# A change to a kernel

A Trainium2 kernel in raw Bass. Each change is traced through the code before it is run; then its result is given, and at the end why.

## The inputs

From the reference program:

~~~python
D_MODEL = 2048
BATCH = 1
SEQ = 256
DEPTH = 1
MIX_WIDTH = D_MODEL
HEAD_DIM = 128
DELTA_WIDTH = MIX_WIDTH // 2
N_DELTA_HEADS = DELTA_WIDTH // HEAD_DIM
DILATED_WIDTH = MIX_WIDTH - DELTA_WIDTH
N_DILATED_HEADS = DILATED_WIDTH // HEAD_DIM
DILATION_PAIRS = ((128, 1), (512, 4), (2048, 16))
N_BRANCH = 3
ATTN_BLOCK = 128
DELTA_CHUNK = 64
SHORT_CONV_WIDTH = 5
FFN_CONV_WIDTH = 3
D_FF = 5632
ROPE_THETA = 500000.0
ROT_DIM = HEAD_DIM // 4
NORM_EPS = 1e-6
NEG_INF = -1e30
PROJ_WIDTH = 4 * DELTA_WIDTH + 4 * N_DELTA_HEADS + 3 * N_BRANCH * DILATED_WIDTH
CTX_LEN = 256
GRID_W = 64
W_BRANCH = D_MODEL // 2
NA_HEADS = 16
NA_HEAD_DIM = W_BRANCH // NA_HEADS
NA_WIN_H = 8
NA_WIN_W = 16
POOL_WINDOWS = (2, 4, 8, 16)
POOL_GROUPS = len(POOL_WINDOWS)
POOL_GROUP_DIM = W_BRANCH // POOL_GROUPS
RWKV_HEAD_DIM = 64
RWKV_HEADS = W_BRANCH // RWKV_HEAD_DIM
RWKV_LORA = 64
RMS_EPS = 1e-6
LNX_EPS = 64e-5
NEG_INF_2 = -1e30
D_IN = int(sum(IN_SIZES))
def setup_inputs(seed=0):
    out = dict(first_inputs(seed))
    for name, value in second_inputs(seed + 1).items():
        if name != "x":
            out[name + "_2"] = value
    return out
def setup_inputs(seed=0):
    import zlib
    import numpy as np
    out = dict(_drawn_inputs(seed))
    spreads = {}
    factors = {'norm_mix_w': 3.861,
     'delta_norm_w': 6.03,
     'norm_ffn_w': 3.936,
     'norm_final_w': 2.72,
     'norm_g_2': 3.874,
     'b_mod_2': 3.989,
     'na_rpb_2': 200.0,
     'pool_scale_2': 17.894,
     'rw_w2_2': 8.0,
     'rw_k_k_2': 38.0,
     'rw_k_a_2': 4.713,
     'rw_lnx_g_2': 64.0,
     'rw_lnx_b_2': 200.0}
    for name, (base, spread) in spreads.items():
        noise = np.random.default_rng([zlib.crc32(name.encode()), seed]).standard_normal(out[name].shape)
        drawn = base * np.exp(spread * noise) if base else spread * noise
        out[name] = jnp.asarray(drawn.astype(out[name].dtype))
    for name, factor in factors.items():
        out[name] = (out[name] * factor).astype(out[name].dtype)
    return out
~~~

## The kernel

This version passes the check below. Parts that the changes do not touch are left out, as marked.

~~~python
import concourse.bass as bass
from concourse import mybir
import numpy as np
F32 = mybir.dt.float32
FR = mybir.dt.float32r
I32 = mybir.dt.int32
ACT = mybir.ActivationFunctionType
ALU = mybir.AluOpType
AX = mybir.AxisListType
P = 128
D = 2048
KT = D // P
T = 256
TT = T // P
HEADS = 8
# ... lines 16 to 18 left out
EPS = 1e-6
NEG = -1e30
NBR = 3
# ... lines 22 to 25 left out
WT = 8
class Chain:
    def __init__(self, eng, sem):
        self.eng, self.sem, self.n, self.it, self.per = eng, sem, 0, None, 0
    def enter(self, it, per):
        self.it, self.per, self.base = it, per, self.n
# ... lines 32 to 34 left out
        self.it = None
# ... lines 36 to 48 left out
def at(p, add=0, div=1, mul=1):
    k, it, per = p
    v = (k // div + add) * mul
    return v if it is None else it * (per // div * mul) + v
# ... lines 53 to 100 left out
        lo, hi = np.maximum(t - win // 2, 0), np.minimum(t + win // 2, T)
# ... lines 102 to 113 left out
def program(nc, a, out):
    base = -(-nc.sbuf_base // 64) * 64
    sems, mem = {}, {}
    def S(name):
        if name not in sems:
            sems[name] = nc.alloc_semaphore(name)
        return sems[name]
    def place(name, kb, shape, dtype=F32):
        mem[name] = nc.alloc_sbuf_tensor_at(name, shape, dtype, offset=base + int(kb * 1024))
        return mem[name]
    cc, ncc = const_columns()
    ring = place("ring", 0, [P, 2, KT * P])
    w_hi = place("w_hi", 16, [P, 2, KT * P], FR)
    w_lo = place("w_lo", 32, [P, 2, KT * P], FR)
    x_hi = place("x_hi", 48, [P, KT, T], FR)
    x_lo = place("x_lo", 64, [P, KT, T], FR)
    consts = place("consts", 80, [P, ncc])
    small = place("small", 87.3125, [P, 1100])
    C = lambda name, j=0, n=P: consts[:, cc[name][0] + j * n:cc[name][0] + (j + 1) * n]
# ... lines 133 to 136 left out
    g_mix, g_ffn, g_fin = smalls(0, 16), smalls(16, 16), smalls(32, 16)
# ... lines 138 to 141 left out
    CUR = 470
# ... lines 143 to 154 left out
    mixed = place("mixed", W0 + 16, [P, KT, T])
    D0 = W0 + 32
    raw = place("raw", D0, [P, 12, T + 4])
    Sv = place("Sv", D0, [P, 3, 2, 4, P])
    qkv = place("qkv", D0 + 12.25, [P, 12, T])
    Oacc = place("Oacc", D0 + 12.25 + 8, [P, 4, T])
    zg = place("zg", D0 + 24.25, [P, 4, T])
# ... lines 162 to 171 left out
    sq = place("sq", I0, [P, KT, T])
    dinv = (NT, N_, A_, AT, B2, B2T, A4, XT, M_)
    PS = nc.alloc_psum_tensor("banks", [P, 8, 512], F32)
    banks = [PS[:, i, :] for i in range(8)]
# ... lines 176 to 180 left out
    first, n = {}, 0
    for name, per, trips in plan:
        first[name] = n
        n += per * trips
    total = n
    def act_split(act, p, w=KT * P):
        s = p[0] % 2
        act.wait_ge(S(f"panel_loaded{s}"), at(p, 1, 2, 16))
        act.wait_ge(S("panel_used"), at(p, 1))
        nc.scalar.copy(w_hi[:, s, 0:w], ring[:, s, 0:w]).then_inc(S("panel_hi"), 4)
    def dve_split(dve, p, w=KT * P):
        s = p[0] % 2
        dve.wait_ge(S("panel_hi"), at(p, 1, 1, 4))
        nc.vector.tensor_tensor(w_lo[:, s, 0:w], ring[:, s, 0:w], w_hi[:, s, 0:w].bitcast(F32),
                                ALU.subtract).then_inc(S("panel_split"), 1)
# ... lines 196 to 199 left out
    def project(pe, p, rhs, out_ap, tiles=KT):
        s = p[0] % 2
        pe.wait_ge(S("panel_split"), at(p, 3))
        pe.wait_ge(S("proj_read"), at(p, 1))
        for k in range(tiles):
            hi, lo = w_hi[:, s, k * P:(k + 1) * P], w_lo[:, s, k * P:(k + 1) * P]
            xh, xl = rhs(k)
            nc.tensor.matmul(out_ap, hi, xh, start=k == 0, stop=False)
            nc.tensor.matmul(out_ap, hi, xl, start=False, stop=False)
            last = nc.tensor.matmul(out_ap, lo, xh, start=False, stop=k == tiles - 1)
        last.then_inc(S("panel_used"), 1)
    def project2(pe, p, rhs, bank):
# ... lines 212 to 214 left out
        both = bank[:, :].rearrange("p (c t) -> p c t", c=2)
        for k in range(KT):
            hi, lo = w_hi[:, s, k * P:(k + 1) * P], w_lo[:, s, k * P:(k + 1) * P]
            xh, xl = rhs(k)
# ... lines 219 to 221 left out
        last.then_inc(S("panel_used"), 1)
    rhs_x = lambda k: (x_hi[:, k, :], x_lo[:, k, :])
    pbank = lambda p, n=T: banks[6 + p[0] % 2][:, 0:n]
    bars = {}
    def barrier(eng):
        bars[id(eng)] = bars.get(id(eng), 0) + 1
        eng.drain().then_inc(S("phase_done"), 1)
        eng.wait_ge(S("phase_done"), 4 * bars[id(eng)])
# ... lines 230 to 236 stand in the diff
    def norm_act(act, c, src):
        nc.scalar.activation(sq[:, :, :], src, ACT.Square).then_inc(S("sq_ready"), 1)
        act.wait_ge(S("var_ready"), c)
        nc.scalar.activation(rstd, rstd, ACT.Sqrt).then_inc(S("std_ready"), 1)
    rstd = mixed[:, 0, :]
    def norm_dve(dve, ch, c, src, dst):
        dve.wait_ge(S("ss_ready"), c)
        nc.vector.tensor_scalar(rstd, banks[0][:, 0:T], 1.0 / D, EPS, ALU.mult, ALU.add).then_inc(S("var_ready"), 1)
        dve.wait_ge(S("std_ready"), c)
# ... lines 246 to 261 stand in the diff
    def inv8(sg, k):
        return at((sg[0] * 8 + k, sg[1], sg[2] * 8))
# ... lines 264 to 373 left out
    def inv_pool(pool, sg, buf):
        NT, N_, A_, AT, B2, B2T, A4, XT, M_ = buf
        for h in range(2):
            pool.wait_ge(S("inv_act"), inv12(sg, 1 + h))
            nc.gpsimd.tensor_tensor(A_[:, h], N_[:, h], bc(C("block8")), ALU.mult).then_inc(S("inv_pool"), 1)
        for l in range(3):
            for h in range(2):
                if l:
# ... lines 382 to 402 stand in the diff
        act.wait_ge(S("gate_step"), 4)
        nc.scalar.activation(gtmp[:, :, 0:16], gtmp[:, :, 0:16], ACT.Ln, bias=1.0).then_inc(S("gate_step"), 1)
        nc.scalar.activation(alog, alog, ACT.Exp).then_inc(S("gate_step"), 1)
        nc.scalar.activation(beta[:, :, 0:16], banks[0][:, 0:TT * P].rearrange("p (t c) -> p t c", t=TT)[:, :, 16:32],
# ... lines 407 to 412 stand in the diff
        dt_b = dtb.rearrange("p (a c) -> p a c", a=1).to_broadcast([P, TT, 16])
        ga = gates_f[:, :, 0:16]
        ch(nc.vector.tensor_tensor(ga, cols[:, :, 0:16], dt_b, ALU.add))
        ch(nc.vector.tensor_scalar(gtmp[:, :, 0:16], ga, -1.0, None, ALU.mult))
        nc.vector.tensor_tensor(gtmp[:, :, 0:16], gtmp[:, :, 0:16], ga, ALU.min).then_inc(S("gate_step"), 1)
        ch(nc.vector.tensor_scalar(ga, ga, 0.0, None, ALU.max))
        dve.wait_ge(S("gate_step"), 7)
# ... lines 420 to 433 left out
            last = nc.tensor.matmul(banks[b][:, :], C("ones"), sq[:, 2 * b:2 * b + 2, :], start=True, stop=True)
# ... lines 435 to 511 left out
            last = nc.tensor.matmul(banks[b][:, :], C("ones"), sq[:, 2 * b:2 * b + 2, :], start=True, stop=True)
# ... lines 513 to 517 left out
    def delta_act(act, it, fill):
# ... lines 519 to 535 stand in the diff
        act.wait_ge(S("sums_ready"), n1(1, 1))
# ... lines 537 to 540 left out
        nc.scalar.activation(sq[:, 8:16, :], sq[:, 8:16, :], ACT.Sqrt).then_inc(S("qk_std"), 1)
# ... lines 542 to 548 left out
        for tau in range(2):
# ... lines 550 to 556 left out
            for d in range(2):
                ti = delta_tile(d, tau)
                act.wait_ge(S("xt_ready"), at((tau * 2 + d + 1, it, 4)))
                for j in range(4):
                    last = nc.scalar.activation(Kt[:, d, j, :], ktok[:, ti, j, :], ACT.Copy,
                                                scale=esum[:, 1, ti, d, j:j + 1])
                last.then_inc(S("kt_ready"), 1)
            for c in range(2):
                F(1)
                for d in range(2):
# ... lines 567 to 572 left out
                    for j in range(4):
                        last = nc.scalar.activation(Vn[rows, d, j, :], b4(2 + d)[rows, j, :], ACT.Copy,
                                                    scale=bcur[rows, ti, d, j:j + 1])
# ... lines 576 to 579 left out
        nc.scalar.activation(sq[:, 0:4, :], Oacc[:, :, :], ACT.Square).then_inc(S("o_sq"), 1)
        F(2)
        act.wait_ge(S("o_var"), n1(1, 1))
        nc.scalar.activation(sq[:, 4:8, :], sq[:, 4:8, :], ACT.Sqrt).then_inc(S("o_std"), 1)
        for _ in fill:
# ... lines 585 to 599 stand in the diff
                                                          ALU.mult, ALU.add)
# ... lines 601 to 702 left out
        for j in range(2):
            r = slice(4 + 2 * j, 6 + 2 * j)
            ch(nc.vector.reciprocal(sq[:, r, :], sq[:, r, :]))
# ... lines 706 to 711 stand in the diff
            pass
    def delta_pool(pool, it):
        for tau in range(2):
            for d in range(2):
                pool.wait_ge(S("nt_raw"), at((tau * 2 + d + 1, it, 4)))
                nc.gpsimd.tensor_tensor(NT[:, d], NT[:, d], bc(C("before", d)), ALU.mult).then_inc(S("nt_ready"), 1)
                nc.gpsimd.tensor_tensor(QKT[:, d], QKT[:, d], bc(C("upto", d)), ALU.mult).then_inc(S("qkt_ready"), 1)
            inv_pool(pool, (tau, it, 2), dinv)
    mask3 = place("mask3", D0, [P, TT, NBR, T])
# ... lines 721 to 724 left out
    PT = place("PT", D0 + 33, [P, NBR * TT, T])
    cosb = place("cosb", D0 + 39, [32, T])
    sinb = place("sinb", D0 + 40, [32, T])
    rot = place("rot", D0 + 41, [32, 2, T])
# ... lines 729 to 742 stand in the diff
        ch(nc.vector.tensor_copy(pos_n[:, :], nf[:, :]))
        ch(nc.vector.tensor_copy(nf[:, :], pos_n[:, :]))
# ... lines 745 to 751 left out
        ch(nc.vector.tensor_tensor(sin0[:, :], ang[:, :], nf[:, :], ALU.add))
# ... lines 753 to 759 stand in the diff
        nc.scalar.activation(cos0[:, :], cos0[:, :], ACT.Sin).then_inc(S("angles"), 1)
# ... lines 761 to 764 left out
    modS = (place("modS0", 118, [P, P]), place("modS2", D0 + 47, [P, P]))
    EV = (place("EV0", 120, [P, 4, T]), place("EV2", D0 + 43, [P, 4, T]))
    cond_in = place("cond_in", 204.5, [P, 2 * KT])
# ... lines 768 to 771 left out
    MODS = {n: m for m, n in enumerate(list(range(0, 17)) + list(range(18, 35)) + list(range(36, 50)))}
    LAST = HEADS - 1
    def mpanel(n):
        seg = 2 if n >= 36 else n // 18
        return (first[f"mix{seg}"] + n - MIX0[seg], None, 0)
    def part_index(n):
        b, kind = divmod(n % 9, 3)
# ... lines 779 to 785 stand in the diff
    def mix_store(sp, n):
        if n < 9 * LAST:
            sp.wait_ge(S("ev_ready"), n + 1)
            sp.dma_start(qkv_d[n // 9, :, part_index(n), :], EV[n // 36][:, n % 4, :]).then_inc(S(f"ev_stored{n % 4}"), 16)
    def mix_pe(pe, seg):
        for n in range(MIX0[seg], MIX0[seg + 1]):
            p = mpanel(n)
            s = p[0] % 2
            pe.wait_ge(S("panel_split"), at(p, 3))
            pe.wait_ge(S("proj_read"), at(p, 1))
            for q in range(4):
                if q == 0 and n in MODS:
# ... lines 798 to 806 left out
                    last.then_inc(S("mod_used"), 1)
                for k in range(4 * q, 4 * q + 4):
                    hi, lo = w_hi[:, s, k * P:(k + 1) * P], w_lo[:, s, k * P:(k + 1) * P]
                    xh, xl = rhs_x(k)
# ... lines 811 to 813 left out
                if q == 3:
                    last.then_inc(S("panel_used"), 1)
                if q == 2 and n > MIX0[seg] and n - 1 in MODS:
                    pe.wait_ge(S("mod_copied"), MODS[n - 1] + 1)
# ... lines 818 to 842 stand in the diff
    def mix_act(act, seg):
        for n in range(MIX0[seg], MIX0[seg + 1]):
            p = mpanel(n)
# ... lines 846 to 853 stand in the diff
                        act.wait_ge(S("mod_folded"), MODS[n - 1] + 1)
                        nc.scalar.copy(MOD[:, MODS[n - 1], :], banks[6 + s][:, 384:386]).then_inc(S("proj_read"), 1)
                    if q == 0:
                        act.wait_ge(S(f"panel_loaded{s}"), at(ahead(p, 1), 1, 2, 16))
                        act.wait_ge(S("panel_used"), at(p, 2))
# ... lines 859 to 865 stand in the diff
        for n in range(MIX0[seg], MIX0[seg + 1]):
            p = mpanel(n)
# ... lines 868 to 883 stand in the diff
            s = p[0] % 2
            if k0 == 0:
                pe.wait_ge(S("panel_split"), at(p, 3))
# ... lines 887 to 893 stand in the diff
            if k1 == KT:
                last.then_inc(S("panel_used"), 1)
    def dil_pe(pe, fill):
        F = filler(fill)
        for h in range(HEADS):
            u = h % 2
            if h == LAST:
                for _ in fill:
                    pass
                pe.wait_ge(S("proj_read"), at(mpanel(71), 3))
# ... lines 904 to 920 left out
            last.then_inc(S("scored"), 1)
            for b in range(NBR):
                for t in range(TT):
                    m = 2 * b + t
# ... lines 925 to 931 stand in the diff
                pe.wait_ge(S("p_ready"), 2 * h + q + 1)
                for m in range(2 * NBR):
                    o = b4(2 * q)[:, m, :] if m < 4 else b4(1)[:, 2 * q + m - 4, :]
                    last = nc.tensor.transpose(o, Sc[:, q, m * P:(m + 1) * P], C("ident"))
# ... lines 936 to 939 left out
            for m in range(2 * NBR):
                last = nc.tensor.matmul(banks[3][:, 0:T], VT[:, m // 2, m % 2, :], PT[:, m, :],
# ... lines 942 to 957 stand in the diff
            if h == LAST:
# ... lines 959 to 964 left out
            act.wait_ge(S("v_turned"), h + 1)
# ... lines 966 to 981 left out
        act.wait_ge(S("dil_out"), HEADS)
        whole_act(act, 2)
    def dil_dve(dve, ch, fill):
# ... lines 985 to 990 stand in the diff
            u = h % 2
# ... lines 992 to 1004 left out
            if h == LAST:
# ... lines 1006 to 1012 stand in the diff
                nc.vector.scalar_tensor_tensor(Sc[:, q, 0:512], banks[2 * q][:, :], QSCALE, mk[:, 0:512],
# ... lines 1014 to 1030 left out
            nc.vector.tensor_copy(mixed[:, HEADS + h, :], banks[3][:, 0:T]).then_inc(S("dil_out"), 1)
            F(2)
# ... lines 1033 to 1039 stand in the diff
                pool.wait_ge(S(f"ev_stored{r}"), 16 * ((9 * h + 8 - r) // 4 + 1))
            if h >= 2:
                pool.wait_ge(S("scored"), h - 1)
# ... lines 1043 to 1064 stand in the diff
    fcv = place("fcv", W0 + 108.25, [P, 2, 2, T])
    def up_pe(pe, it):
        for k in range(4):
            p = (first["up"] + k, it, 4)
            project(pe, p, rhs_x, pbank(p))
    def up_act(act, it):
# ... lines 1071 to 1079 stand in the diff
            act.wait_ge(S("up_prod"), at((j + 1, it, 2)))
            nc.scalar.copy(h_hi[:, bass.ds(it * 2 + j, 1), :], fcv[:, j, 0:1, :]).then_inc(S("up_hi"), 1)
    def up_dve(dve, ch, it):
# ... lines 1083 to 1088 stand in the diff
                ch(nc.vector.tensor_scalar(fcv[:, j, g, :], fraw[:, j, g, 0:T], w(0), None, ALU.mult))
                ch(nc.vector.scalar_tensor_tensor(fcv[:, j, g, :], fraw[:, j, g, 1:1 + T], w(1), fcv[:, j, g, :],
                                                  ALU.mult, ALU.add))
                nc.vector.scalar_tensor_tensor(fcv[:, j, g, :], fraw[:, j, g, 2:2 + T], w(2), fcv[:, j, g, :],
# ... lines 1093 to 1097 left out
            nc.vector.tensor_tensor(h_lo[:, bass.ds(it * 2 + j, 1), :], fcv[:, j, 0:1, :],
                                    h_hi[:, bass.ds(it * 2 + j, 1), :].bitcast(F32), ALU.subtract).then_inc(S("h_ready"), 1)
    NC8, NP22 = 8, 22
    def down_pe(pe, it):
        for g in range(NC8 * FT):
# ... lines 1103 to 1110 left out
            hi, lo = (w[:, s, (g % KT) * P:(g % KT + 1) * P] for w in (w_hi, w_lo))
# ... lines 1112 to 1125 left out
    def down_dve(dve, it):
        c = 0
        for k in range(NP22):
            tick(dve, dve_split, (first["down"] + k, it, NP22))
            while c < NC8 and (c + 1) * FT <= (k + 1) * KT:
                dve.wait_ge(S("down_ready"), at((c + 1, it, NC8)))
                xc = x[:, bass.ds(it * NC8 + c, 1), :]
# ... lines 1133 to 1144 left out
    xk_hi = place("xk_hi", 48, [P, 2, KT, T], FR)
    xk_lo = place("xk_lo", 108, [P, 2, KT, T], FR)
    xc = place("xc", 140, [P, KT, T])
    B24 = place("B24", 140, [P, 3 * WT, T])
# ... lines 1149 to 1155 stand in the diff
    def norm2_act(act, n, src, c, hi):
        if c:
            act.wait_ge(S("mod_split"), 1)
        nc.scalar.activation(sq2[:, :, :], src, ACT.Square).then_inc(S("sq_ready"), 1)
        act.wait_ge(S("var_ready"), n)
        nc.scalar.activation(rstd2[:, :], rstd2[:, :], ACT.Sqrt).then_inc(S("std_ready"), 1)
        if hi is not None:
            act.wait_ge(S("modulated"), c + 1)
            nc.scalar.copy(hi, sq2[:, :, :]).then_inc(S("mod_hi"), 1)
    def norm2_dve(dve, ch, n, src, c, hi, lo):
        dve.wait_ge(S("ss_ready"), n)
        nc.vector.tensor_scalar(rstd2[:, :], banks[0][:, 0:T], 1.0 / D, EPS, ALU.mult, ALU.add).then_inc(S("var_ready"), 1)
# ... lines 1168 to 1607 left out
        last = nc.vector.tensor_tensor(w_lo[:, s, c], ring[:, s, c], w_hi[:, s, c].bitcast(F32), ALU.subtract)
# ... lines 1609 to 1621 left out
            nc.vector.tensor_tensor(MG[:, :, :], wbank(p), g, ALU.mult).then_inc(S("proj_read"), 1)
        else:
            nc.vector.tensor_tensor(g, wbank(p), g, ALU.mult).then_inc(S("proj_read"), 1)
# ... lines 1625 to 2318 left out
            nc.vector.tensor_tensor(t, wbank(p), TG[:, op % 2], ALU.mult).then_inc(S("proj_read"), 1)
# ... lines 2320 to 2337 left out
    def last_pe(pe, it, k0=0):
# ... lines 2339 to 2346 left out
    def last_dve(dve, it, k0=0, more=True):
        for k in range(2):
            p = (first["wout2"] + k0 + k, it, 2)
            dve.wait_ge(S("panel_used"), at(p, 3))
            if it is None:
                xt, gate = x[:, k0 + k:k0 + k + 1, :], MOD[:, 2 * KT + k0 + k, 0:1]
            else:
                xt, gate = x[:, bass.ds(it * 2 + k, 1), :], MOD[:, bass.ds(it * 2 + (2 * KT + k), 1), 0:1].rearrange("p a c -> p (a c)")
            nc.vector.scalar_tensor_tensor(xt, pbank(p).rearrange("p (a t) -> p a t", a=1), gate, xt,
                                           ALU.mult, ALU.add).then_inc(S("proj_read"), 1)
            if more:
# ... lines 2358 to 2364 stand in the diff
        def load(p, panel, w=KT * P):
            s = p[0] % 2
            sp.wait_ge(S("panel_split"), at(p, 1))
# ... lines 2368 to 2375 stand in the diff
                    if c and 1 <= k <= 3:
                        mix_store(sp, 18 * c - 4 + k)
            elif name in ("mix0", "mix1", "mix2"):
                n0 = MIX0[int(name[-1])]
                for n in range(n0, n0 + per):
                    load(mpanel(n), a["w_dil"][n, :, :])
                    if n > n0 and n - 1 in MODS:
                        mod_load(sp, MODS[n - 1])
                    if n - 3 >= (n0 if name != "mix2" else 33):
# ... lines 2385 to 2391 stand in the diff
                    if n >= 4:
                        fill_store(sp, n - 4)
            elif name == "tail":
# ... lines 2395 to 2401 left out
            else:
                with sp.Fori(0, trips) as it:
                    for k in range(per):
                        load((first[name] + k, it, per), one_of(a[src[name]], it * per + k))
    @block.tensor
# ... lines 2407 to 2424 stand in the diff
        with pe.Fori(0, 2) as it:
            down_pe(pe, it)
        barrier(pe)
        norm_pe(pe, 3)
        barrier(pe)
        norm2_pe(pe, 0, 4)
        norm2_pe(pe, 1, 5)
        barrier(pe)
        with pe.Fori(0, 4) as it:
            na_pe(pe, it)
        barrier(pe)
        pe.wait_ge(S("tables_loaded"), 48)
        with pe.Fori(0, 4) as it:
            pool_pe(pe, it)
        barrier(pe)
# ... lines 2440 to 2446 stand in the diff
        with pe.Fori(0, 7) as it:
            last_pe(pe, it)
        last_pe(pe, None, 14)
        barrier(pe)
        norm2_pe(pe, 0, 6)
# ... lines 2452 to 2474 stand in the diff
        act.sem_inc(S("down_read"), 2)
        act.sem_inc(S("proj_read"), 2 * NP22)
        with act.Fori(0, 2) as it:
            down_act(act, it)
        barrier(act)
        norm_act(act, 3, x[:, :, :])
        barrier(act)
        norm2_act(act, 4, x[:, :, :], 0, xk_hi[:, 0])
        norm2_act(act, 5, xc[:, :, :], 1, xk_hi[:, 1])
        barrier(act)
# ... lines 2485 to 2493 left out
        barrier(act)
# ... lines 2495 to 2498 left out
        barrier(act)
        norm2_act(act, 6, x[:, :, :], 0, None)
    @block.vector
# ... lines 2502 to 2525 stand in the diff
            ch.enter(it, CHAIN["up"])
            up_dve(dve, ch, it)
            ch.leave(22)
        with dve.Fori(0, 2) as it:
# ... lines 2530 to 2536 stand in the diff
        dve.wait_ge(S("block2_loaded"), 48)
# ... lines 2538 to 2543 left out
        barrier(dve)
# ... lines 2545 to 2548 left out
        barrier(dve)
        with dve.Fori(0, 4) as it:
# ... lines 2551 to 2557 stand in the diff
        kv_dve(dve, ch)
        barrier(dve)
# ... lines 2560 to 2565 left out
        barrier(dve)
# ... lines 2567 to 2569 left out
    def _(pool):
# ... lines 2571 to 2584 stand in the diff
        pool.dma_start(xc[:, :, :], a["ctx"]).then_inc(S("block2_loaded"), 16)
        pool.dma_start(ctab, a["ctab"]).then_inc(S("block2_loaded"), 16)
        pool.wait_ge(S("block2_loaded"), 48)
        barrier(pool)
# ... lines 2589 to 2593 left out
        barrier(pool)
# ... lines 2595 to 2616 left out
def host_arrays(i):
# ... lines 2618 to 2623 left out
    gates = np.zeros((D, P), np.float32)
# ... lines 2625 to 2640 left out
    small = [per_channel(i["norm_mix_w"][0]), per_channel(i["norm_ffn_w"][0]), per_channel(i["norm_final_w"]), cw,
# ... lines 2642 to 2677 left out
    o["cond"] = tiled(np.stack([i["c_2"][0], i["c_ctx_2"]]))
# ... lines 2679 to 2691 left out
~~~

## The check

Each version is built for the chip and then run in the instruction-level simulator with its race detector on. The run must end, and the outputs must be finite and agree with the reference within bounds. A version can fail by a data race, a semaphore race, a deadlock, NaN or inf, wrong values, a read of memory that it has not written, or a refusal by the build. The simulator fills memory that was never written with NaN and refuses most reads of bytes that still belong to an earlier tile.

## Change 1, to the kernel above

~~~diff
--- before.py
+++ after.py
@@ -230,7 +230,7 @@
     for i in range(2):
         S(f"panel_loaded{i}")
     def norm_pe(pe, c):
-        pe.wait_ge(S("sq_ready"), c)
+        pe.wait_ge(S("sq_ready"), 18 + c)
         for k in range(KT):
             last = nc.tensor.matmul(banks[0][:, 0:T], C("ones"), sq[:, k, :], start=k == 0, stop=k == KT - 1)
         last.then_inc(S("ss_ready"), 1)
@@ -246,16 +246,6 @@
         ch(nc.vector.reciprocal(rstd, rstd))
         nc.vector.tensor_tensor(dst, src, rstd.rearrange("p (a t) -> p a t", a=1).to_broadcast([P, KT, T]),
                                 ALU.mult).then_inc(S("normed"), 1)
-    def gain_act(act, c, src, gain):
-        act.wait_ge(S("normed"), c)
-        for k in range(KT):
-            nc.scalar.activation(x_hi[:, k, :], src[:, k, :], ACT.Copy, scale=gain[:, k:k + 1]).then_inc(S("xhi_ready"), 1)
-    def gain_dve(dve, ch, c, src, gain):
-        for k in range(KT):
-            dve.wait_ge(S("xhi_ready"), (c - 1) * KT + k + 1)
-            last = nc.vector.scalar_tensor_tensor(x_lo[:, k, :], src[:, k, :], gain[:, k:k + 1],
-                                                  x_hi[:, k, :].bitcast(F32), ALU.mult, ALU.subtract)
-        last.then_inc(S("xsplit"), 1)
     STEPS = 20
     def step(sg, k):
         return at((sg[0] * STEPS + k, sg[1], sg[2] * STEPS))
@@ -382,21 +372,71 @@
                     pool.wait_ge(S("inv_pe"), step(sg, 5 + 4 * l + h))
                 nc.gpsimd.tensor_tensor(M_[:, h], N_[:, h], bc(C("merge", l)), ALU.mult).then_inc(S("inv_pool"), 1)
     def load_first(pool):
+        pool.dma_start(small[:, 0:CUR], a["small"]).then_inc(S("loaded0"), 16)
         pool.dma_start(consts[:, :], a["consts"]).then_inc(S("loaded0"), 16)
-        pool.dma_start(small[:, 0:CUR], a["small"]).then_inc(S("loaded0"), 16)
+    def load_x(sp, j):
+        sp.dma_start(x[:, 4 * j:4 * j + 4, :], a["x"][:, 4 * j:4 * j + 4, :]).then_inc(S(f"x_loaded{j}"), 16)
+    RS = (place("RS0", 119, [P, T]), place("RS2", D0 + 47.5, [P, T]), place("RSU", 205.5, [P, T]))
+    def split_act(act, k, gain):
+        nc.scalar.activation(x_hi[:, k, :], x[:, k, :], ACT.Copy, scale=gain[:, k:k + 1]).then_inc(S("xh_ready"), 1)
+    def split_dve(dve, n, k, gain):
+        dve.wait_ge(S("xh_ready"), n)
+        nc.vector.scalar_tensor_tensor(x_lo[:, k, :], x[:, k, :], gain[:, k:k + 1], x_hi[:, k, :].bitcast(F32),
+                                       ALU.mult, ALU.subtract).then_inc(S("xl_ready"), 1)
+    def root_act(act, c, r):
+        act.wait_ge(S("var_ready"), c)
+        nc.scalar.activation(r, r, ACT.Sqrt).then_inc(S("std_ready"), 1)
+    def root_dve(dve, ch, c, r):
+        dve.wait_ge(S("ss_ready"), c)
+        nc.vector.tensor_scalar(r, banks[0][:, 0:T], 1.0 / D, EPS, ALU.mult, ALU.add).then_inc(S("var_ready"), 1)
+        dve.wait_ge(S("std_ready"), c)
+        ch(nc.vector.reciprocal(r, r))
+    def start_act(act):
+        act.wait_ge(S("loaded0"), 32)
+        for j in range(4):
+            act.wait_ge(S(f"x_loaded{j}"), 16)
+            for k in range(4 * j, 4 * j + 4):
+                split_act(act, k, g_mix)
+            if j == 1:
+                act_split(act, (0, None, 0))
+            if j == 3:
+                act_split(act, (1, None, 0))
+        for j in range(4):
+            nc.scalar.activation(sq[:, 4 * j:4 * j + 4, :], x[:, 4 * j:4 * j + 4, :], ACT.Square).then_inc(S("sq_ready"), 1)
+        root_act(act, 1, RS[0][:, :])
+    def start_dve(dve, ch):
+        for k in range(KT):
+            if k == 0:
+                dve.wait_ge(S("loaded0"), 32)
+            split_dve(dve, k + 1, k, g_mix)
+            if k == 7:
+                dve_split(dve, (0, None, 0))
+        dve_split(dve, (1, None, 0))
+        root_dve(dve, ch, 1, RS[0][:, :])
     def gates_pe(pe):
         p = (first["gates"], None, 0)
-        project(pe, p, rhs_x, pbank(p))
+        pe.wait_ge(S("panel_split"), at(p, 3))
+        pe.wait_ge(S("proj_read"), at(p, 1))
+        for k in range(KT):
+            if k % 4 == 0:
+                pe.wait_ge(S("xl_ready"), k + 4)
+            hi, lo = w_hi[:, 0, k * P:(k + 1) * P], w_lo[:, 0, k * P:(k + 1) * P]
+            xh, xl = rhs_x(k)
+            nc.tensor.matmul(pbank(p), hi, xh, start=k == 0, stop=False)
+            nc.tensor.matmul(pbank(p), hi, xl, start=False, stop=False)
+            last = nc.tensor.matmul(pbank(p), lo, xh, start=False, stop=k == KT - 1)
+        last.then_inc(S("panel_used"), 1)
+        for k in range(KT):
+            if k % 4 == 0:
+                pe.wait_ge(S("sq_ready"), k // 4 + 1)
+            last = nc.tensor.matmul(banks[0][:, 0:T], C("ones"), sq[:, k, :], start=k == 0, stop=k == KT - 1)
+        last.then_inc(S("ss_ready"), 1)
         pe.wait_ge(S("gate_step"), 1)
         for t in range(TT):
             last = nc.tensor.transpose(banks[0][:, t * P:(t + 1) * P], qkv[:, 0, t * P:(t + 1) * P], C("ident"))
         last.then_inc(S("gate_step"), 1)
     def gates_act(act):
         p = (first["gates"], None, 0)
-        act.wait_ge(S("panel_used"), at(p, 3))
-        nc.scalar.copy(qkv[:, 0, :], pbank(p)).then_inc(S("gate_step"), 1)
-        act.wait_ge(S("gate_step"), 1)
-        act.sem_inc(S("proj_read"), 1)
         tick(act, act_split, p)
         act.wait_ge(S("gate_step"), 3)
         nc.scalar.activation(gtmp[:, :, 0:16], gtmp[:, :, 0:16], ACT.Exp).then_inc(S("gate_step"), 1)
@@ -407,6 +447,10 @@
                              ACT.Sigmoid).then_inc(S("gate_step"), 1)
     def gates_dve(dve, ch):
         p = (first["gates"], None, 0)
+        dve.wait_ge(S("panel_used"), at(p, 3))
+        ch(nc.vector.tensor_tensor(qkv[:, 0, :], pbank(p), RS[0][:, :], ALU.mult))
+        dve.sem_inc(S("gate_step"), 1)
+        dve.sem_inc(S("proj_read"), 1)
         tick(dve, dve_split, p)
         dve.wait_ge(S("gate_step"), 2)
         cols = banks[0][:, 0:TT * P].rearrange("p (t c) -> p t c", t=TT)
@@ -519,17 +563,13 @@
         F = filler(fill)
         for k in range(16):
             p = (first[f"delta{it}"] + k, None, 0)
-            act.wait_ge(S("panel_used"), at(p, 3))
-            if k < 12:
-                act.wait_ge(S("delta_done"), 1 + at((0, it, 1)))
-                nc.scalar.copy(raw[:, k, 2:2 + T], pbank(p)).then_inc(S("proj_read"), 1)
-            else:
-                act.wait_ge(S("delta_done"), 1 + at((0, it, 1)))
-                nc.scalar.activation(zg[:, k - 12, :], pbank(p), ACT.Silu).then_inc(S("proj_read"), 1)
             tick(act, act_split, p)
             if k < 12:
                 act.wait_ge(S("convolved"), at((k + 1, it, 12)))
                 nc.scalar.activation(qkv[:, k, :], qkv[:, k, :], ACT.Silu).then_inc(S("silued"), 1)
+            else:
+                act.wait_ge(S("proj_read"), at(p, 3))
+                nc.scalar.activation(zg[:, k - 12, :], zg[:, k - 12, :], ACT.Silu).then_inc(S("z_gate"), 1)
         n1 = lambda k, per: at((k, it, per))
         act.wait_ge(S("silued"), n1(12, 12))
         nc.scalar.activation(sq[:, 0:8, :], qkv[:, 0:8, :], ACT.Square).then_inc(S("qk_sq"), 1)
@@ -585,15 +625,17 @@
             pass
     def delta_dve(dve, ch, it, fill):
         F = filler(fill)
+        dve.wait_ge(S("delta_done"), 1 + at((0, it, 1)))
         ch(nc.vector.memset(raw[:, :, 0:2], 0.0))
         ch(nc.vector.memset(raw[:, :, T + 2:T + 4], 0.0))
         for k in range(16):
             p = (first[f"delta{it}"] + k, None, 0)
+            dve.wait_ge(S("panel_used"), at(p, 3))
+            dst = raw[:, k, 2:2 + T] if k < 12 else zg[:, k - 12, :]
+            nc.vector.tensor_tensor(dst, pbank(p), RS[0][:, :], ALU.mult).then_inc(S("proj_read"), 1)
             if k < 12:
                 dve.wait_ge(S("proj_read"), at(p, 3))
                 w = lambda j: cw_qkv[:, it * 60 + k * 5 + j:it * 60 + k * 5 + j + 1]
-                if k == 0:
-                    dve.wait_ge(S("delta_done"), 1 + at((0, it, 1)))
                 ch(nc.vector.tensor_scalar(qkv[:, k, :], raw[:, k, 0:T], w(0), None, ALU.mult))
                 for j in range(1, 5):
                     last = nc.vector.scalar_tensor_tensor(qkv[:, k, :], raw[:, k, j:j + T], w(j), qkv[:, k, :],
@@ -706,6 +748,7 @@
             F(1)
             last = nc.vector.tensor_tensor(sq[:, r, :], Oacc[:, 2 * j:2 * j + 2, :], sq[:, r, :], ALU.mult)
         ch(last)
+        dve.wait_ge(S("z_gate"), 4 * it + 4)
         nc.vector.scalar_tensor_tensor(mixed[:, it * 4:it * 4 + 4, :], sq[:, 4:8, :], dnorm, zg[:, :, :],
                                        ALU.mult, ALU.mult).then_inc(S("delta_done"), 1)
         for _ in fill:
@@ -729,14 +772,14 @@
     cos0 = place("cos0", 116, [32, T])
     sin0 = place("sin0", 117, [32, T])
     pos_i = place("pos_i", 118, [32, T], I32)
-    pos_n = place("pos_n", 119, [32, T], I32)
+    pos_n = place("pos_n", 121, [32, T], I32)
     ang = place("ang", 122, [32, T])
     nf = place("nf", 123, [32, T])
     amax, arec, asum = stat[:, 0:4], stat[:, 4:8], stat[:, 8:12]
     PI = 3.1415925
     def angles_dve(dve, ch):
         nc.vector.memset(CC[:, :, :], 0.0).then_inc(S("cond_clear"), 1)
-        dve.wait_ge(S("pos_loaded"), 16)
+        dve.wait_ge(S("side_loaded"), 32)
         ch(nc.vector.tensor_copy(ang[:, :], pos_i[:, :]))
         ch(nc.vector.tensor_scalar(ang[:, :], ang[:, :], one("freq")[0:32, :], None, ALU.mult))
         ch(nc.vector.tensor_scalar(nf[:, :], ang[:, :], 0.15915494309189535, None, ALU.mult))
@@ -753,7 +796,7 @@
         ch(nc.vector.tensor_scalar(cos0[:, :], cos0[:, :], -PI, PI, ALU.max, ALU.min))
         nc.vector.tensor_scalar(sin0[:, :], sin0[:, :], -PI, PI, ALU.max, ALU.min).then_inc(S("angles"), 1)
     def angles_act(act):
-        act.wait_ge(S("cond_loaded"), 16)
+        act.wait_ge(S("side_loaded"), 32)
         act.wait_ge(S("cond_clear"), 1)
         nc.scalar.activation(CC[:, :, 0:2], cond_in[:, :].rearrange("p (k c) -> p k c", c=2), ACT.Silu).then_inc(S("cond_ready"), 1)
         act.wait_ge(S("angles"), 1)
@@ -779,7 +822,8 @@
         return 2 * b + kind if kind < 2 else 6 + b
     def mod_load(sp, m):
         if m < 2:
-            sp.wait_ge(S("normed"), 1)
+            sp.wait_ge(S("ss_ready"), 1)
+            sp.wait_ge(S("xl_ready"), KT)
         else:
             sp.wait_ge(S("mod_used"), m - 1)
         sp.dma_start(mod_ring[:, m % 2, :], a["w_mod"][m, :, :]).then_inc(S(f"mod_loaded{m % 2}"), 16)
@@ -818,25 +862,24 @@
                     nc.tensor.matmul(banks[7 - s][:, 384:386], modS[seg // 2][:, :], C("fold", 0, 2),
                                      start=True, stop=True).then_inc(S("mod_folded"), 1)
                 yield
-    def mix_evict(act, n):
+    def mix_evict(dve, n):
         p = mpanel(n)
-        act.wait_ge(S("panel_used"), at(p, 3))
+        dve.wait_ge(S("panel_used"), at(p, 3))
         if n >= 9 * LAST:
             if n == 9 * LAST:
-                act.wait_ge(S("scored"), HEADS - 2)
-                act.wait_ge(S("v_turned"), HEADS - 2)
+                dve.wait_ge(S("scored"), HEADS - 2)
+                dve.wait_ge(S("v_turned"), HEADS - 2)
             i = part_index(n)
             dst = QK[LAST % 2][:, i, :] if i < 6 else VC[LAST % 2][:, i - 6, :]
         else:
-            if n == 36:
-                act.wait_ge(S("delta_done"), 3)
             if n >= 4:
-                act.wait_ge(S(f"ev_stored{n % 4}"), 16 * (n // 4))
+                dve.wait_ge(S(f"ev_stored{n % 4}"), 16 * (n // 4))
             dst = EV[n // 36][:, n % 4, :]
-        nc.scalar.copy(dst, pbank(p)).then_inc(S("ev_ready"), 1)
-        if n in MODS:
-            act.wait_ge(S("mod_used"), MODS[n] + 1)
-            nc.scalar.copy(modS[n // 36][:, :], banks[6 + p[0] % 2][:, T:T + P]).then_inc(S("mod_copied"), 1)
+        nc.vector.tensor_tensor(dst, pbank(p), RS[n // 36][:, :], ALU.mult).then_inc(S("ev_ready"), 1)
+    def mod_copy(act, n):
+        act.wait_ge(S("ev_ready"), n + 1)
+        act.wait_ge(S("mod_used"), MODS[n] + 1)
+        nc.scalar.copy(modS[n // 36][:, :], banks[6 + mpanel(n)[0] % 2][:, T:T + P]).then_inc(S("mod_copied"), 1)
     def mix_free(act, n):
         act.wait_ge(S("ev_ready"), n + 1)
         act.sem_inc(S("proj_read"), 1)
@@ -846,8 +889,8 @@
             s = (p[0] + 1) % 2
             for q in range(4):
                 if n > MIX0[seg]:
-                    if q == 0:
-                        mix_evict(act, n - 1)
+                    if q == 1 and n - 1 in MODS:
+                        mod_copy(act, n - 1)
                     if q == 1 and n - 1 not in MODS:
                         mix_free(act, n - 1)
                     if q == 3 and n - 1 in MODS:
@@ -859,7 +902,6 @@
                     c = slice(512 * q, 512 * q + 512)
                     nc.scalar.copy(w_hi[:, s, c], ring[:, s, c]).then_inc(S("panel_hi"), 1)
                 yield
-        mix_evict(act, n)
         mix_free(act, n)
         act_split(act, ahead(p))
     def mix_dve(dve, seg):
@@ -868,16 +910,26 @@
             s = (p[0] + 1) % 2
             for q in range(4):
                 if n > MIX0[seg]:
+                    if q == 0:
+                        mix_evict(dve, n - 1)
                     dve.wait_ge(S("panel_hi"), at(p, 1, 1, 4) + q + 1)
                     c = slice(512 * q, 512 * q + 512)
                     last = nc.vector.tensor_tensor(w_lo[:, s, c], ring[:, s, c], w_hi[:, s, c].bitcast(F32), ALU.subtract)
                     if q == 3:
                         last.then_inc(S("panel_split"), 1)
                 yield
+        mix_evict(dve, n)
         dve_split(dve, ahead(p))
     def s_out(q, b):
         return banks[2 * q][:, b * T:(b + 1) * T] if b < 2 else banks[1][:, q * T:(q + 1) * T]
     PARTS = ((0, 8), (8, 14), (14, 16))
+    mx_hi = place("mx_hi", D0 + 48.5, [P, KT, T], FR)
+    mx_lo = place("mx_lo", D0 + 64.5, [P, KT, T], FR)
+    sqw = place("sqw", D0, [P, 2, T])
+    def wout_sum(pe, k):
+        pe.wait_ge(S("sq_ready"), 4 + k + 1)
+        nc.tensor.matmul(banks[0][:, 0:T], C("ones"), sqw[:, k % 2, :], start=k == 0,
+                         stop=k == KT - 1).then_inc(S("wout_sum"), 1)
     def wout_tiles(pe, k0, k1):
         for j in range(2):
             p = (first["wout"] + j, None, 0)
@@ -887,7 +939,7 @@
                 pe.wait_ge(S("proj_read"), at(p, 1))
             for k in range(k0, k1):
                 hi, lo = w_hi[:, s, k * P:(k + 1) * P], w_lo[:, s, k * P:(k + 1) * P]
-                xh, xl = rhs_x(k)
+                xh, xl = mx_hi[:, k, :], mx_lo[:, k, :]
                 nc.tensor.matmul(pbank(p), hi, xh, start=k == 0, stop=False)
                 nc.tensor.matmul(pbank(p), hi, xl, start=False, stop=False)
                 last = nc.tensor.matmul(pbank(p), lo, xh, start=False, stop=k == KT - 1)
@@ -925,7 +977,7 @@
                     last = nc.tensor.transpose(b4(4 + m // 4)[:, m % 4, :], VC[u][:, b, t * P:(t + 1) * P], C("ident"))
             last.then_inc(S("v_turned"), 1)
             if h == LAST:
-                pe.wait_ge(S("mixed_ready"), 2)
+                pe.wait_ge(S("whole_ready"), 2)
                 wout_tiles(pe, 0, 14)
             F(10)
             for q in range(TT):
@@ -942,16 +994,16 @@
                                         start=m == 0, stop=m == 2 * NBR - 1)
             last.then_inc(S("dil_mixed"), 1)
             F(2)
-        pe.wait_ge(S("mixed_ready"), 3)
+        pe.wait_ge(S("whole_ready"), 3)
         wout_tiles(pe, 14, KT)
     def whole_act(act, i):
         k = slice(*PARTS[i])
-        nc.scalar.copy(x_hi[:, k, :], mixed[:, k, :]).then_inc(S("mixed_hi"), 1)
+        nc.scalar.copy(mx_hi[:, k, :], mixed[:, k, :]).then_inc(S("whole_hi"), 1)
     def whole_dve(dve, i):
         k = slice(*PARTS[i])
-        dve.wait_ge(S("mixed_hi"), i + 1)
-        nc.vector.tensor_tensor(x_lo[:, k, :], mixed[:, k, :], x_hi[:, k, :].bitcast(F32),
-                                ALU.subtract).then_inc(S("mixed_ready"), 1)
+        dve.wait_ge(S("whole_hi"), i + 1)
+        nc.vector.tensor_tensor(mx_lo[:, k, :], mixed[:, k, :], mx_hi[:, k, :].bitcast(F32),
+                                ALU.subtract).then_inc(S("whole_ready"), 1)
     def dil_act(act, fill):
         F = filler(fill)
         for h in range(HEADS):
@@ -985,6 +1037,7 @@
         F = filler(fill)
         dve.wait_ge(S("angles"), 3)
         nc.vector.tensor_copy(cosb[:, :], cos0[:, :])
+        nc.vector.tensor_copy(RS[1][:, :], RS[0][:, :])
         ch(nc.vector.tensor_copy(sinb[:, :], sin0[:, :]))
         wide = lambda ap: ap.rearrange("p (a t) -> p a t", a=1).to_broadcast([32, 2, T])
         for h in range(HEADS):
@@ -1006,7 +1059,7 @@
                 whole_dve(dve, 0)
             F(4)
             if h == 0:
-                dve.wait_ge(S("masks_loaded"), 16)
+                dve.wait_ge(S("side_loaded"), 48)
             dve.wait_ge(S("scored"), h + 1)
             for q in range(TT):
                 mk = mask3[:, q].rearrange("p b t -> p (b t)")
@@ -1033,7 +1086,7 @@
         whole_dve(dve, 2)
     def dil_pool(pool):
         pool.wait_ge(S("delta_done"), 3)
-        pool.dma_start(mask3[:, :, :, :], a["mask3"]).then_inc(S("masks_loaded"), 16)
+        pool.dma_start(mask3[:, :, :, :], a["mask3"]).then_inc(S("side_loaded"), 16)
         for h in range(LAST):
             u = h % 2
             for r in range(4):
@@ -1043,22 +1096,32 @@
                 pool.wait_ge(S("v_turned"), h - 1)
             pool.dma_start(QK[u][:, :, :], qkv_d[h, :, 0:6, :]).then_inc(S(f"dil_loaded{u}"), 16)
             pool.dma_start(VC[u][:, :, :], qkv_d[h, :, 6:9, :]).then_inc(S(f"dil_loaded{u}"), 16)
-    def add_pe(pe, it):
-        for k in range(2):
-            p = (first["wout"] + 2 + k, it, 2)
-            project(pe, p, rhs_x, pbank(p))
-    def add_act(act, it):
-        for k in range(2):
-            p = (first["wout"] + k, it, 2)
+    def add_pe(pe):
+        for k in range(2, KT):
+            p = (first["wout"] + k, None, 0)
+            project(pe, p, lambda t: (mx_hi[:, t, :], mx_lo[:, t, :]), pbank(p))
+            wout_sum(pe, k - 2)
+        for k in range(KT - 2, KT):
+            wout_sum(pe, k)
+        pe.sem_inc(S("ss_ready"), 1)
+    def add_act(act):
+        for k in range(KT):
+            p = (first["wout"] + k, None, 0)
             act.wait_ge(S("proj_read"), at(p, 3))
+            split_act(act, k, g_ffn)
+            if k >= 2:
+                act.wait_ge(S("wout_sum"), k - 1)
+            nc.scalar.activation(sqw[:, k % 2, :], x[:, k, :], ACT.Square).then_inc(S("sq_ready"), 1)
             tick(act, act_split, p)
-    def add_dve(dve, it):
-        for k in range(2):
-            p = (first["wout"] + k, it, 2)
+        root_act(act, 2, RS[2][:, :])
+    def add_dve(dve, ch):
+        for k in range(KT):
+            p = (first["wout"] + k, None, 0)
             dve.wait_ge(S("panel_used"), at(p, 3))
-            xc = x[:, bass.ds(it * 2 + k, 1), :]
-            nc.vector.tensor_tensor(xc, pbank(p).rearrange("p (a t) -> p a t", a=1), xc, ALU.add).then_inc(S("proj_read"), 1)
+            nc.vector.tensor_tensor(x[:, k, :], pbank(p), x[:, k, :], ALU.add).then_inc(S("proj_read"), 1)
+            split_dve(dve, KT + k + 1, k, g_ffn)
             tick(dve, dve_split, p)
+        root_dve(dve, ch, 2, RS[2][:, :])
     h_hi = place("h_hi", W0 + 16, [P, FT, T], FR)
     h_lo = place("h_lo", W0 + 60, [P, FT, T], FR)
     fraw = place("fraw", W0 + 104, [P, 2, 2, T + 2])
@@ -1071,9 +1134,6 @@
         for j in range(2):
             for g in range(2):
                 p = (first["up"] + 2 * j + g, it, 4)
-                act.wait_ge(S("panel_used"), at(p, 3))
-                act.wait_ge(S("h_ready"), 1 + at((j, it, 2)))
-                nc.scalar.copy(fraw[:, j, g, 1:1 + T], pbank(p)).then_inc(S("proj_read"), 1)
                 tick(act, act_split, p)
             act.wait_ge(S("up_conv"), at((2 * j + 1, it, 4)))
             nc.scalar.activation(fcv[:, j, 0, :], fcv[:, j, 0, :], ACT.Silu).then_inc(S("up_silu"), 1)
@@ -1083,6 +1143,8 @@
         for j in range(2):
             for g in range(2):
                 p = (first["up"] + 2 * j + g, it, 4)
+                dve.wait_ge(S("panel_used"), at(p, 3))
+                nc.vector.tensor_tensor(fraw[:, j, g, 1:1 + T], pbank(p), RS[2][:, :], ALU.mult).then_inc(S("proj_read"), 1)
                 tick(dve, dve_split, p)
                 dve.wait_ge(S("proj_read"), at(p, 3))
                 w = lambda c: cw_ffn[:, bass.ds(it * 12 + (j * 6 + g * 3 + c), 1)]
@@ -1149,7 +1211,7 @@
     sq2 = place("sq2", 168, [P, KT, T])
     rstd2 = place("rstd2", 184, [P, T])
     def norm2_pe(pe, c, src_sem_count):
-        pe.wait_ge(S("sq_ready"), src_sem_count)
+        pe.wait_ge(S("sq_ready"), 18 + src_sem_count)
         for k in range(KT):
             last = nc.tensor.matmul(banks[0][:, 0:T], C("ones"), sq2[:, k, :], start=k == 0, stop=k == KT - 1)
         last.then_inc(S("ss_ready"), 1)
@@ -2358,7 +2420,7 @@
                 tick(dve, dve_split, p)
     block_cm = nc.Block()
     block = block_cm.__enter__()
-    src = {"gates": "w_gates", "delta0": "w_delta", "delta1": "w_delta", "wout": "w_out", "up": "w_up", "down": "w_down",
+    src = {"delta0": "w_delta", "delta1": "w_delta", "wout": "w_out", "up": "w_up", "down": "w_down",
            "na": "w_na", "pool": "w_pool", "lora": "w_lora", "kv": "w_kv", "wout2": "w_out2"}
     @block.sync
     def _(sp):
@@ -2368,8 +2430,14 @@
             sp.dma_start(ring[:, s, 0:w], panel).then_inc(S(f"panel_loaded{s}"), 16)
         def one_of(w, i):
             return w[bass.ds(i, 1), :, :].rearrange("a p c -> (a p) c")
+        load_x(sp, 0)
+        load_x(sp, 1)
         for name, per, trips in plan:
-            if name in ("delta0", "delta1"):
+            if name == "gates":
+                load((0, None, 0), a["w_gates"][0, :, :])
+                load_x(sp, 2)
+                load_x(sp, 3)
+            elif name in ("delta0", "delta1"):
                 c = int(name[-1])
                 for k in range(per):
                     load((first[name] + k, None, 0), a["w_delta"][16 * c + k, :, :])
@@ -2385,7 +2453,7 @@
                         mix_store(sp, n - 3)
                 if name == "mix2":
                     sp.wait_ge(S("mod_used"), 48)
-                    sp.dma_start(x[:, :, :], a["x"]).then_inc(S("x_again"), 16)
+                    sp.dma_start(x[:, :, :], a["x"]).then_inc(S("x_loaded0"), 16)
             elif name == "fill":
                 for n in range(NF):
                     load(fpanel(n), fill_weight(n))
@@ -2407,18 +2475,12 @@
     def _(pe):
         pe.sem_inc(S("panel_used"), 2)
         pe.wait_ge(S("loaded0"), 32)
-        norm_pe(pe, 1)
-        pe.wait_ge(S("xsplit"), 1)
         gates_pe(pe)
         for it in range(2):
             delta_pe(pe, it, mix_pe(pe, it))
         dil_pe(pe, mix_pe(pe, 2))
-        with pe.Fori(0, 7) as it:
-            add_pe(pe, it)
-        barrier(pe)
-        norm_pe(pe, 2)
-        pe.wait_ge(S("xsplit"), 2)
-        barrier(pe)
+        add_pe(pe)
+        pe.wait_ge(S("xl_ready"), 2 * KT)
         with pe.Fori(0, 22) as it:
             up_pe(pe, it)
         pe.wait_ge(S("h_ready"), 1 + FT)
@@ -2440,7 +2502,7 @@
         lora_pe(pe)
         kv_pe(pe)
         barrier(pe)
-        pe.wait_ge(S("whole_ready"), 1)
+        pe.wait_ge(S("whole_ready"), 4)
         rw_pe(pe, fill_pe(pe))
         tail_pe(pe)
         pe.wait_ge(S("merge_lo"), WT)
@@ -2452,23 +2514,13 @@
     @block.scalar
     def _(act):
         act.sem_inc(S("proj_read"), 2)
-        act_split(act, (0, None, 0))
-        act_split(act, (1, None, 0))
-        act.wait_ge(S("x_loaded"), 16)
-        act.wait_ge(S("loaded0"), 32)
-        norm_act(act, 1, x[:, :, :])
-        gain_act(act, 1, sq, g_mix)
+        start_act(act)
         gates_act(act)
         angles_act(act)
         for it in range(2):
             delta_act(act, it, mix_act(act, it))
         dil_act(act, mix_act(act, 2))
-        with act.Fori(0, 8) as it:
-            add_act(act, it)
-        barrier(act)
-        norm_act(act, 2, x[:, :, :])
-        gain_act(act, 2, sq, g_ffn)
-        barrier(act)
+        add_act(act)
         with act.Fori(0, 22) as it:
             up_act(act, it)
         act.wait_ge(S("proj_read"), first["down"] + 2)
@@ -2502,24 +2554,14 @@
     def _(dve):
         ch = Chain(dve, S("dve_chain"))
         dve.sem_inc(S("panel_split"), 2)
-        dve_split(dve, (0, None, 0))
-        dve_split(dve, (1, None, 0))
-        dve.wait_ge(S("x_loaded"), 16)
-        dve.wait_ge(S("loaded0"), 32)
-        norm_dve(dve, ch, 1, x[:, :, :], sq[:, :, :])
-        gain_dve(dve, ch, 1, sq, g_mix)
+        start_dve(dve, ch)
         gates_dve(dve, ch)
         angles_dve(dve, ch)
         for it in range(2):
             delta_dve(dve, ch, it, mix_dve(dve, it))
         dil_dve(dve, ch, mix_dve(dve, 2))
-        dve.wait_ge(S("x_again"), 16)
-        with dve.Fori(0, 8) as it:
-            add_dve(dve, it)
-        barrier(dve)
-        norm_dve(dve, ch, 2, x[:, :, :], sq[:, :, :])
-        gain_dve(dve, ch, 2, sq, g_ffn)
-        barrier(dve)
+        dve.wait_ge(S("x_loaded0"), 32)
+        add_dve(dve, ch)
         ch(nc.vector.memset(fraw[:, :, :, 0:1], 0.0))
         ch(nc.vector.memset(fraw[:, :, :, T + 1:T + 2], 0.0))
         with dve.Fori(0, 22) as it:
@@ -2530,7 +2572,7 @@
             down_dve(dve, it)
         barrier(dve)
         norm_dve(dve, ch, 3, x[:, :, :], x[:, :, :])
-        dve.wait_ge(S("normed"), 3)
+        dve.wait_ge(S("normed"), 1)
         wide = lambda g: g.rearrange("p (k a) -> p k a", a=1).to_broadcast([P, KT, T])
         ch(nc.vector.tensor_tensor(x[:, :, :], x[:, :, :], wide(g_fin), ALU.mult))
         barrier(dve)
@@ -2551,7 +2593,7 @@
             pool_dve(dve, it)
         barrier(dve)
         rw_params_dve(dve, ch)
-        dve.wait_ge(S("whole_hi"), 1)
+        dve.wait_ge(S("whole_hi"), 4)
         nc.vector.tensor_tensor(b_lo[:, 0:2 * WT, :], B24[:, 0:2 * WT, :], b_hi[:, 0:2 * WT, :].bitcast(F32),
                                 ALU.subtract).then_inc(S("whole_ready"), 1)
         only_split(dve, "lora", 1, None)
@@ -2571,14 +2613,11 @@
         load_first(pool)
         for name in ("delta_done", "h_ready", "na_out", "pool_out", "nvt_ready", "npt_ready"):
             pool.sem_inc(S(name), 1)
-        pool.dma_start(x[:, :, :], a["x"]).then_inc(S("x_loaded"), 16)
-        pool.dma_start(cond_in[:, :], a["cond"]).then_inc(S("cond_loaded"), 16)
-        pool.dma_start(pos_i[:, :], a["pos"]).then_inc(S("pos_loaded"), 16)
+        pool.dma_start(cond_in[:, :], a["cond"]).then_inc(S("side_loaded"), 16)
+        pool.dma_start(pos_i[:, :], a["pos"]).then_inc(S("side_loaded"), 16)
         for it in range(2):
             delta_pool(pool, it)
         dil_pool(pool)
-        barrier(pool)
-        barrier(pool)
         barrier(pool)
         barrier(pool)
         pool.dma_start(small2[:, 0:184], a["small2"]).then_inc(S("block2_loaded"), 16)
~~~

### Trace

1. The hunks in order.
- norm_pe and norm2_pe: `sq_ready` targets move by 18.
- gain_act and gain_dve leave, and with them `xhi_ready` and `xsplit`.
- load_x, `RS`, split_*, root_* and start_* arrive: x in four DMAs on `x_loaded{j}`, `xh_ready`, `xl_ready`, sq in four parts.
- gates_*: the sum of squares goes into banks[0] after the projection; DVE evicts with RS[0].
- delta_*: eviction moves from ACT to DVE; `z_gate` is new.
- pos_n moves to 121; `side_loaded` covers cond, pos and mask3.
- mod_load: new waits. mix_evict moves to DVE; mod_copy is on ACT.
- mx_hi, mx_lo and sqw are new; whole_* takes `whole_hi` and `whole_ready`.
- add_*: unrolled over 16 panels, with wout_sum in banks[0] and a bare `pe.sem_inc(S("ss_ready"), 1)`.
- up_*: DVE evicts with RS[2].
- Blocks: two barriers removed per engine, `normed` 3 becomes 1, `whole_*` 1 becomes 4, x reload on `x_loaded0`.

2. Does the start run? SP loads x parts 0 and 1, panel 0 (`panel_split` is preset to 2), x parts 2 and 3, then panel 1. ACT splits k=0..7, then panel 0: `panel_loaded0` ≥ 16, `panel_used` ≥ 1 of a preset 2. DVE follows by `xh_ready` 1..8, then dve_split on `panel_hi` 4, giving `panel_split` 3. PE takes that, then `xl_ready` 4, 8, 12, 16. The squares give `sq_ready` 1..4, PE raises `ss_ready` on its last matmul, DVE raises `var_ready`, ACT `std_ready`. No cycle.

3. Gates: may `dve.sem_inc(S("gate_step"), 1)` fire before qkv is written? The tensor_tensor is wrapped in ch, which stands for a chain increment and a wait, so both sequencer increments follow completion. Banks[0] was read by root_dve earlier on DVE, and PE transposes into it only after `gate_step` 1. Closed.

4. Placement. EV0 at 120 to 124 and `mixed` from W0+16 fit W0 = 92, D0 = 124 (mx_lo then ends at D0+80.5 = 204.5, where cond_in starts). RS0 covers 119..120, beside pos_i at 118..119 and pos_n at 121..122. RS[1] covers 171.5..172.5, behind modS2 (171..171.5) and before mx_hi (172.5). RSU is 205.5..206.5. The placements of CC and MOD are left out, so their distance from RSU cannot be formed.

5. Is RS[0] overwritten while needed? It lies in mixed tile 11, written for h=3. `nc.vector.tensor_copy(RS[1][:, :], RS[0][:, :])` comes at the start of dil_dve and is followed by a ch instruction on the same in-order engine. Evictions n=0..35 use RS[0], n=36..71 use RS[1] through `RS[n // 36]`. The removed `delta_done` 3 wait stood on ACT; DVE itself issues that delta's last instruction before dil_dve.

6. `side_loaded`: 32 needs both cond and pos in full, since the mask DMA is issued only after `delta_done` 3, which DVE reaches after angles_dve. 48 needs all three. `x_loaded0`: ACT's 16 can only be the first part; the reload comes after `mod_used` 48, and DVE waits for 32. Mod ring over x: `ss_ready` 1 implies every square has read x, `xl_ready` 16 every split. Good.

7. In the delta and mix phases `proj_read` now has two incrementing engines. Boundary mix0 to delta1: DVE evicts n=17 and raises `ev_ready`; ACT runs mix_free, then act_split(ahead); DVE's dve_split waits for that `panel_hi`, and only then reaches delta1's eviction. So ACT's increment precedes DVE's next one. delta0 to mix0: ACT increments only after `ev_ready`, behind DVE's increments. No ambiguous count appears.

8. delta_dve: k=0 and k=11 write raw and wait for own `proj_read` before convolving; k=12..15 write zg, ACT applies Silu after `proj_read` at(p,3), and DVE's final product waits for `z_gate` 4, then 8. The memsets of raw now sit behind `delta_done`.

9. add_*: trip k=0: DVE adds into x, ACT sees `proj_read`, writes x_hi, squares into sqw slot 0 (`sq_ready` 5). k=2: ACT waits `wout_sum` 1, raised by sum 0, which PE issues after project(2); that projection needs only the split from ACT's k=0 trip. k=15: ACT waits `wout_sum` 14, writes slot 1, `sq_ready` 20. `xh_ready` counts 17..32 match `KT + k + 1`. No deadlock, and slot reuse is guarded.

10. What orders the end of that sum with its reader? PE runs wout_sum(14) and wout_sum(15), each matmul carrying `.then_inc(S("wout_sum"), 1)`, then `pe.sem_inc(S("ss_ready"), 1)` with no PE wait on `wout_sum` 16 and no drain. The Trainium skill's PSUM page says that sequencer-only semaphore operations wait merely for earlier instructions to be dispatched, so such an increment can fire while a matmul is in flight. It says that the increment must ride on the producing instruction or a drain.

11. Can another wait close it? DVE in root_dve waits `ss_ready` 2, then reads `banks[0][:, 0:T]`. Its earlier waits are `panel_used` for panel 15, which precedes sums 14 and 15 in PE order, `xh_ready` 32, and the tick's `panel_hi`, raised by ACT after its square 15. ACT's highest `wout_sum` wait is 14, covering sums 0..13. Nobody waits for 15 or 16. `sq_ready` 20 only starts matmul 15. So the PE write of sum 15 (and 14) and the DVE read of bank 0 have no order: same bytes, same bank and quadrants. Elsewhere bare increments that signal finished work follow a completion wait: mix_free waits `ev_ready`, and the removed gates_act lines waited `gate_step` 1 before `act.sem_inc`. The open question of step 10 ends here as a fault.

12. Remaining counts. `sq_ready`: 4+16=20, then 21 = 18+3, 22, 23, 24. `ss_ready`, `var_ready` and `std_ready` reach 2 before norm 3. `normed` is 1 at norm 3. `whole_*` is 3 before block 2, so 4 is right. Barriers: two fewer on all four engines. up_pe waits `xl_ready` 32. fraw (196..200.03) and fcv (200.25..204.25) lie over mx_lo, but DVE has seen all 16 `panel_used` before writing them.

13. Weighing. Start, eviction and renamed counts hold up as far as printed. The first expected failure is the bank 0 read in root_dve for c=2, unordered with the final wout_sum matmuls because `ss_ready` is raised by the sequencer. The missing order exists on every schedule, so the race detector should report it before values matter. The forecast is a data race, with some doubt left over how the simulator times a bare PE increment.

Verdict before the run: it fails with a data race (chance of passing: 17 in 100).

### Result

The version failed with a data race.

~~~text
PsumBankConflict: PSUM bank conflict (core 0): DVE READ(banks) and the earlier PE WRITE(banks) both use PSUM bank 0, partitions 0-31, and nothing orders them: the earlier instruction is PE instruction #7862 and engine DVE is only synchronized with PE instructions through #7860.
Prior Instruction I-9872 :  PE Matmult wait:S[sq_ready]>=20 out=[dt.float32@banks_set:[[4096, 128], [1, 256]]] in=[dt.float32@sqw_111_set+256:[[512, 128], [1, 256]], dt.float32@consts_54_set:[[1861, 128], [1, 128]]] start_tensor_calc=False stop_tensor_calc=True tile_size=(128, 128) tile_position=(0, 0)  update:S[wout_sum]++1
Current Instruction I-30735 : DVE TensorScalarPtr wait:S[ss_ready]>=2 out=[dt.float32@RSU_83_set:[[256, 128], [1, 256]]] in=[dt.float32@banks_set:[[4096, 128], [1, 256]], 0.00048828125, 0.000001] op0=AluOpType.mult reverse0=False op1=AluOpType.add reverse1=False apply_transpose=False is_tensor_scalar_addr=False is_scalar_tensor_tensor=False is_tensor_tensor_scan=False negate_second_output=False  update:S[var_ready]++1
~~~

## Trying a fix

Steps 10 and 11 found it: PE #7862, sum 15 (`sq_ready` 20), carries only `wout_sum`, while DVE's bank 0 read waits `ss_ready` 2 and is synchronized through #7860. PE must wait for `wout_sum` 16 before its bare increment, which keeps the later counts.

~~~diff
--- before.py
+++ after.py
@@ -1104,4 +1104,5 @@
         for k in range(KT - 2, KT):
             wout_sum(pe, k)
+        pe.wait_ge(S("wout_sum"), KT)
         pe.sem_inc(S("ss_ready"), 1)
     def add_act(act):
~~~

All 16 sums raise `wout_sum` on completion, so 16 proves that every write to bank 0 has landed, and `ss_ready` 2 carries that to DVE. ACT's highest target stays 14, and the matmuls need only earlier squares, so no cycle arises and no count changes. The remaining risk is a fault that this one hid in the feed-forward part or in left-out placements; the printed counts there agree, so a pass is likelier. Chance of passing: 80 in 100.

The patched version passed the check.

The run confirms that the wait on PE gives the DVE read its missing order, and that no second fault shows under the check; the patched version was not run on a chip. The patch cures the fault. It gives up only that PE may no longer issue past the last sums before they complete. A DVE wait for `wout_sum` 16 ahead of its read of bank 0 would be another place; no run tested that.

## Why change 1 failed

The deciding rule is in the Trainium skill's PSUM page: a sequencer-only increment follows the dispatch, not the completion, of earlier engine instructions.

Before the change, `norm_pe(pe, 2)` raised `ss_ready` with `last.then_inc(S("ss_ready"), 1)`, on the last matmul itself, so its completion stood behind the count. On a chip the unrepaired read may collide with the write (`PSUM_COLLISION`) or take an incomplete sum; not run there.

The trace in hindsight. The forecast was right. Steps 10 and 11 decided it, and both hold: the bare increment, then the search for any other wait. The result settles the doubt over how the simulator treats a bare PE increment. Step 4 left the distance of CC and MOD from RSU open, and steps 3 and 4 rest on left-out lines for ch, W0, CC and MOD; the patched version passed, so these do no harm under the check. The runs showed no second fault.

To carry over. When a change signals the end of an engine's work, such as a matmul chain on PE, with a separate `sem_inc` on that engine, check that the engine first waits on the last instruction's own completion count, or that the reader is ordered behind that instruction some other way.
